# A change to a kernel

A Trainium2 kernel in raw Bass. Each change is traced through the code before it is run; then its result is given, and at the end why.

## The inputs

From the reference program:

~~~python
D_MODEL = 1024
BATCH = 1
SEQ = 1024
DEPTH = 2
N_MIXERS = 3
POOL_WINDOWS = (2, 4, 8, 16)
POOL_GROUPS = len(POOL_WINDOWS)
POOL_GROUP_DIM = D_MODEL // POOL_GROUPS
SGU_CHUNK = 128
SGU_WIDTH = D_MODEL
SGU_HEAD_DIM = 128
SGU_HEADS = SGU_WIDTH // SGU_HEAD_DIM
MLA_HEADS = 16
MLA_Q_LORA = 256
MLA_KV_LORA = 128
MLA_NOPE = 128
MLA_ROPE = 64
MLA_V = 128
ROPE_THETA = 10000.0
Q_BLOCK = 128
D_FF = 4 * D_MODEL
RMS_EPS = 1e-6
LN_EPS = 1e-5
MAX_POS_OFFSET = 4096
N_POOL_LAYERS = len(range(0, DEPTH, N_MIXERS))
N_SGU_LAYERS = len(range(1, DEPTH, N_MIXERS))
N_MLA_LAYERS = len(range(2, DEPTH, N_MIXERS))
DEPTH_2 = 1
GRID_W = 64
HEAD_DIM = 64
D_MIX = D_MODEL
A_HEADS = 8
A_KV_HEADS = 2
B_HEADS = 8
A_WIDTH = A_HEADS * HEAD_DIM
A_KV_WIDTH = A_KV_HEADS * HEAD_DIM
B_WIDTH = B_HEADS * HEAD_DIM
SPLITS = (A_WIDTH, A_KV_WIDTH, A_KV_WIDTH, A_WIDTH, B_WIDTH, B_WIDTH, B_WIDTH, B_WIDTH)
D_IN = sum(SPLITS)
AXIS_DIM = HEAD_DIM // 2
ROPE_PAIRS = AXIS_DIM // 2
def setup_inputs(seed=0):
    out = dict(first_inputs(seed))
    for name, value in second_inputs(seed + 1).items():
        if name != "x":
            out[name + "_2"] = value
    return out
def setup_inputs(seed=0):
    import zlib
    import numpy as np
    out = dict(_drawn_inputs(seed))
    spreads = {}
    factors = {'sgu_ln_g': 4.222,
     'sgu_ln_b': 8.0,
     'sgu_b_s': 2.808,
     'norm_gain_2': 8.0,
     'q_norm_a_2': 8.0,
     'k_norm_a_2': 8.0,
     'na_rpb_2': 35.89,
     'final_norm_gain_2': 7.776}
    for name, (base, spread) in spreads.items():
        noise = np.random.default_rng([zlib.crc32(name.encode()), seed]).standard_normal(out[name].shape)
        drawn = base * np.exp(spread * noise) if base else spread * noise
        out[name] = __import__('jax').numpy.asarray(drawn.astype(out[name].dtype))
    for name, factor in factors.items():
        out[name] = (out[name] * factor).astype(out[name].dtype)
    return out
~~~

## The kernel

This version passes the check below. Parts that the changes do not touch are left out, as marked.

~~~python
import concourse.bass as bass
import numpy as np
from concourse import mybir
F32 = mybir.dt.float32
F32R = mybir.dt.float32r
ALU = mybir.AluOpType
ACT = mybir.ActivationFunctionType
AX_X = mybir.AxisListType.X
P = 128
S = 1024
D = 1024
KT = D // P
NH = 2
H = S // NH
F = 4 * D
UC = 256
UNIT = KT * UC
CHUNKS = F // UC
FT = UC // P
MODS = 6 * KT
STAGES = 4
A_BANKS, D_BANKS = 2, 4
# ... lines 23 to 50 left out
STEPS = ("start opening prepare ahead split weights_lo ada mods norm pool up down values normalise_v spatial gates mix "
         "resplit spill project scale_x rotation heads v_a silu plain vals attend_start attend attend_end "
         "finish").split()
class Tally:
    def __init__(self):
        self.n = dict.fromkeys("u w c uc un a d t h b q s st n sp ada mod x g o ol r v v2 vg".split(), 0)
# ... lines 57 to 62 left out
    def add(self, **more):
        for name, k in more.items():
            self.n[name] += k
# ... lines 66 to 85 left out
def reach(eng, sem, count):
    if not isinstance(count, int) or count > 0:
        eng.wait_ge(sem, count)
def build(nc, x_in, cols_in, const_in, ada_w, pool_w, sgu_in, sgu_ws, sgu_bs, sgu_out, w1, w2,
# ... lines 90 to 104 left out
    mod = sb("mod", [P, 2, MODS])
# ... lines 106 to 109 left out
    both = sb("both", [P, 4])
# ... lines 111 to 113 left out
    X = sb("X", [P, KT, S])
# ... lines 115 to 126 left out
    SQ = sb("SQ", [P, 2, H])
# ... lines 128 to 143 left out
    PW = sb("PW", [P, UNIT], at=m_at + 32 * S)
# ... lines 145 to 149 left out
    PG = sb("PG", [P, KT, S], at=h_at)
    PF = sb("PF", [P, 16], at=m_at + 4 * H + 24 * (PAD + S) )
    acc2 = sb("acc2", [P, D], at=m_at + 28 * S)
# ... lines 153 to 191 left out
    PS_ALL = nc.alloc_psum_tensor("banks", [P, 8, H], F32)
    A, Dn, B6, B7 = PS_ALL[:, 0:2, :], PS_ALL[:, 2:6, :], PS_ALL[:, 6, :], PS_ALL[:, 7, :]
    SB_, TP, OB = PS_ALL[:, 0:4, :], PS_ALL[:, 4:6, :], PS_ALL[:, 6:8, :]
# ... lines 195 to 200 left out
    def half(hf):
        return slice(hf * H, (hf + 1) * H)
    def value_bank(c, t):
        return PS_ALL[:, ((0, 1, 3, 4, 5, 6, 7, 2), (0, 1, 3, 4, 5, 2, 0, 1))[c][t], :]
    def stats(hf):
        return (B6, A[:, 1, :])[hf]
    def pair_of(hf, v):
        return stats(hf)[:, 0:8].rearrange("p (t v) -> p v t", v=2)[:, v, :]
    def tile(order, i):
        return (i // KT, i % KT) if order == "down" else (i % 4 // 2, 2 * (i // 4) + i % 2)
# ... lines 211 to 217 stand in the diff
        return KT - 2 - n // 2 * 2 + n % 2
    def mod_columns(cc):
        return Dn[:, 0, cc * KT:cc * KT + KT] if cc < 2 else A[:, 0, cc * KT:cc * KT + KT]
    def row_bank(cc, h):
        return PS_ALL[0:1, (2, 4, 0)[cc] + h, :]
    def half_of(r):
        return r % 4 // 2 if r < 8 else r - 8
    sem = nc.alloc_semaphore
    cols_loaded, const_loaded = sem("cols_loaded"), sem("const_loaded")
# ... lines 227 to 231 left out
    d_ready, d_free = sem("d_ready"), sem("d_free")
    tb_ready = sem("tb_ready")
    ta_ready = sem("ta_ready")
    hi_done, lo_done = sem("hi_done"), sem("lo_done")
    sq_done, sum_done, stat_done = sem("square_done"), sem("sum_done"), sem("stat_done")
# ... lines 237 to 299 left out
    def walk(eng, parts):
        do = {**dict.fromkeys(STEPS, nothing), **parts}
        T = Tally()
# ... lines 303 to 305 left out
        def mods(l, cc):
            do["mods"](T, l, cc)
            T.add(mod=1)
        def split(src, kind=None):
            do["split"](T, src)
            if kind != "down":
# ... lines 312 to 318 left out
                T.stored[(T.n["o"] + i) % SLOTS] += dmas
        def step(kind, nxt, counts, *args):
            if nxt is not None:
                split(nxt, kind)
            else:
                T.n["uc"] = T.n["un"]
            do[kind](T, *args)
            if "o" in counts:
                stores(kind, *args)
# ... lines 328 to 339 stand in the diff
        do["pool"](T)
        T.add(u=21, ada=8, mod=4, w=2, c=1, b=16, g=1, d=16)
        T.n["un"] = T.n["u"]
        def mlp(l, ada_passes):
            def up(par, nxt, first=False):
                step("up", nxt, A4, par, first)
            def down(par, nxt, ahead=4):
                step("down", nxt, D16, mod[:, l, 5 * KT:6 * KT], par, ahead)
            def passes(first, count, with_ada):
                def body(i):
                    for half_pass in range(2):
# ... lines 351 to 355 left out
                        down(half_pass, src_in(w1[l], c + 2))
                    if with_ada:
                        mods(1, i)
                per = dict(u=4, uc=4, un=4, w=4, c=4, a=8, d=32, t=8, h=8)
                if with_ada:
                    per.update(u=8, uc=8, un=8, ada=4, mod=1)
                T.loop(eng, count, per, body)
            split(src_in(w1[l], 1))
            if ada_passes:
                for q in range(4):
                    ada(0, 5, q)
            do["up"](T, 0, True)
            T.add(c=1, **A4)
            if ada_passes:
                T.n["un"] = T.n["u"]
                mods(0, 5)
                passes(0, ada_passes, True)
# ... lines 373 to 379 stand in the diff
        T.add(sp=1)
        norm(2)
        split(src_values(0, 1))
        do["values"](T, 0, range(1))
        T.add(a=1)
        split(src_values(1, 0))
        do["values"](T, 0, range(1, 8))
        T.add(a=7)
        split(src_values(1, 1))
        do["values"](T, 1, range(5))
        T.add(a=5)
        split(src_in(sgu_in, 0))
        do["values"](T, 1, range(5, 8))
        T.add(a=3, c=4)
# ... lines 394 to 406 left out
        T.add(h=2 * KT)
        for j in range(4):
            step("project", src_in(sgu_out, j + 1) if j < 3 else src_in(w1[1], 0), dict(d=4),
                 j, mod[:, 1, 2 * KT:3 * KT], j == 0, 3)
        norm(3, "project")
        do["rotation"](T)
        mlp(1, 0)
        step("down", src_in(w_in2, 0), D16, mod[:, 1, 5 * KT:6 * KT], 1, 0, 4)
        do["spill"](T)
        T.add(sp=1)
        norm(4)
        ahead = [src_in(w_in2, c) for c in range(1, 13)] + [src_in(w_out2, c) for c in range(4)] + [LOADED] * 2
        for T.lead in range(2):
            do["ahead"](T, ahead[T.lead])
        T.lead = 2
# ... lines 422 to 426 left out
        T.add(c=-1)
        do["v_a"](T)
        T.add(a=2)
        do["vals"](T, 0, P, P)
        stores("vals", 0, P, P)
        T.add(c=1, d=8, o=8, ol=8)
# ... lines 433 to 453 left out
        T.add(h=2 * KT)
        for j in range(4):
            step("project", nxt(13 + j) if j < 3 else None, dict(d=4), j, ones[:, 0:KT], j == 0, 5)
        do["scale_x"](T)
        count_norm()
        T.add(x=2 * KT)
# ... lines 460 to 462 left out
    def load_head(eng, T, kind, i, e, what, ahead=0):
# ... lines 464 to 489 left out
    with block:
        @block.sync
        def _(sync):
# ... lines 493 to 501 left out
            def opening(T):
                for k in range(KT):
                    sync.dma_start(X[:, k, :], x_in[k * P:(k + 1) * P, :]).then_inc(x_loaded[k], 16)
                sync.dma_start(const[:], const_in).then_inc(const_loaded, 16)
            def pool(T):
                for u in range(21):
                    if u == 8:
                        sync.dma_start(PW[:].rearrange("p (a n) -> p a n", a=KT), src_pool).then_inc(pool_w_loaded, 16)
# ... lines 510 to 513 left out
            def spill(T):
# ... lines 515 to 517 left out
                for k in range(KT):
                    sync.wait_ge(d_free, T("d", KT + k + 1 - 16))
                    sync.dma_start(x_saved[k * P:(k + 1) * P, :], X[:, k, :]).then_inc(x_stored, 16)
            def spatial(T):
                sync.wait_ge(mod_done, T("mod"))
# ... lines 523 to 525 left out
            def resplit(T):
                sync.wait_ge(x_stored, 16 * KT * T("sp"))
                for k in range(KT):
                    sync.wait_ge(lo_done, T("h", KT + k + 1))
                    sync.dma_start(X[:, k, :], x_saved[k * P:(k + 1) * P, :]).then_inc(x_back_first if k < FT else x_back, 16)
# ... lines 531 to 539 left out
            def heads(T, what, j, nf):
                for i in range(2 * nf):
                    hf, f = i // nf, i % nf
                    hi, lo = out_slot(T, i)
                    if what == "q":
                        pairs = [(QX[s, 4 * j + 2 * f:4 * j + 2 * f + 2, :, half(hf)].rearrange("h p n -> (h p) n"), t)
                                 for s, t in enumerate((hi, lo))]
                    else:
                        pairs = [(KX[s, 2 * kv + r, :, half(hf)], t[HD * kv:HD * kv + HD])
                                 for s, t in enumerate((hi, lo)) for kv in range(2) for r in range(2)]
                    store(T, i, len(pairs), i, pairs)
            def plain(T, what, head):
                dst = QX if what == "q" else KX
                for i in range(4):
                    hf, f = i // 2, i % 2
                    hi, lo = out_slot(T, i)
                    store(T, i, 2, i, [(dst[s, head + 2 * f:head + 2 * f + 2, :, half(hf)].rearrange("h p n -> (h p) n"),
# ... lines 557 to 601 left out
            def rotation(T):
                sync.wait_ge(d_free, T("d"))
                sync.wait_ge(mod_done, T("mod"))
                sync.dma_start(rope[:], rope_in.rearrange("c p n -> p c n")).then_inc(rope_loaded, 16)
            def finish(T):
                sync.wait_ge(d_free, T("d"))
                for hf in range(NH):
                    for k in range(KT):
                        reach(sync, x_scaled, T("x", KT * hf + k + 1 - 16))
                        sync.dma_start(out[k * P:(k + 1) * P, half(hf)], X[:, k, half(hf)]).then_inc(out_done, 16)
# ... lines 612 to 617 left out
        def _(pool):
            def start(T):
                nc.gpsimd.memset(ones[:], 1.0).then_inc(set_ready, 1)
                nc.gpsimd.memset(epsc[:, 0:1], EPS).then_inc(set_ready, 1)
                nc.gpsimd.memset(epsc[:, 1:2], LN_EPS).then_inc(set_ready, 1)
                nc.gpsimd.memset(epsc[:, 2:3], EPS * EPS).then_inc(set_ready, 1)
                nc.gpsimd.memset(PH[:, :, 0:PAD], 0.0).then_inc(set_ready, 1)
                nc.gpsimd.memset(PS[:, :, 0:PAD], 0.0).then_inc(set_ready, 1)
                pool.wait_ge(set_ready, 6)
                for g in range(4):
                    reach(pool, own_window, g)
                    a, b = (ones[:, 0:1], ones[:, 1:2]) if g == 0 else (window[:, g - 1:g], window[:, g - 1:g])
# ... lines 630 to 636 stand in the diff
                if k > 1:
                    last = max(n for n in range(i) if tile(order, n)[0] == hf)
                    pool.wait_ge(sum_done, T("s", adds(order, last)))
                else:
                    reach(pool, stat_done, T("st", 2 * hf if order == "down" else 0))
                first = SQ[:, (i - 1) % 2, :] if k == 1 else acc_sum[:]
                nc.gpsimd.tensor_tensor(acc_sum[:], first, SQ[:, i % 2, :], ALU.add).then_inc(sum_done, 1)
            def constant_term():
                pool.wait_ge(const_loaded, 16)
# ... lines 646 to 651 left out
                nc.gpsimd.tensor_tensor(shift[:].rearrange("p (g d) -> p g d", d=2),
                                        mod[:, 0, 0:KT].rearrange("p (g d) -> p g d", d=2),
                                        window[:].rearrange("p (g d) -> p g d", d=1).broadcast_to([P, 4, 2]),
                                        ALU.mult).then_inc(shift_ready, 1)
            def opening(T):
                for m in range(4):
                    pool.wait_ge(sq_done, 2 * m + 2)
                    at = 2 * m % 4
                    nc.gpsimd.tensor_tensor(XSQ[:, at, :], XSQ[:, at, :], XSQ[:, at + 1, :], ALU.add).then_inc(x_paired, 1)
            def pool_step(T):
                constant_term()
                for j in range(4):
# ... lines 664 to 670 stand in the diff
                        add_squares(T, "down", i)
            def project(T, j, gate, first, then=None):
                for i in range(4 * j, 4 * j + 4):
                    add_squares(T, "project", i)
            def heads(T, what, j, nf):
                if T.n["r"] == 0:
                    pool.wait_ge(lo_done, T("h"))
                    pool.wait_ge(rope_loaded, 16)
                for i in range(2 * nf):
                    head_cos(T.n["r"] + i)
            def head_cos(r):
                pool.wait_ge(qn_done, r + 1)
                reach(pool, rf_done, r - 1)
                nc.gpsimd.tensor_tensor(COS[:, r % 2, :], QN[:, r % 2, :], rope[:, 0, half(half_of(r))],
# ... lines 685 to 711 left out
            def gated(T, g, tile):
# ... lines 713 to 716 left out
                dst = X[part, bass.ds(tile, 1), half(hf)].rearrange("p a n -> p (a n)")
# ... lines 718 to 748 left out
            walk(pool, dict(start=start, opening=opening, pool=pool_step, down=down,
                            spatial=spatial, project=project, heads=heads, attend=attend,
                            attend_end=attend_end))
        @block.scalar
        def _(act):
# ... lines 754 to 758 left out
                act.wait_ge(stage_in[s], T.fill() * 16)
                reach(act, a_ready, T("a"))
                reach(act, d_ready, T("d"))
                nc.scalar.activation(Whi[:, T.n["w"] % 2, :], stage[:, s, :], ACT.Copy).then_inc(w_hi, 1)
            def square(T, order, i, dual=False, flip=0):
                hf, k = tile(order, i)
                if i < 2:
                    reach(act, stat_done, T("st"))
                    reach(act, sum_done, T("s"))
                elif dual:
# ... lines 769 to 782 stand in the diff
                                         bias=epsc[:, 0:1]).then_inc(std1_ready, 1)
                    act.wait_ge(both_ready, hf + 1)
                source = both[:] if dual else stats(hf)[:, 0:4]
                nc.scalar.activation(std[:], source, ACT.Sqrt, scale=1.0 / D,
                                     bias=epsc[:, 2:3] if dual else epsc[:, 0:1]).then_inc(std_ready, 1)
            def norm_hi(T, which, n):
                hf, k = n // KT, n % KT
                shift = 0.0 if which == 4 else mod[:, which // 2, (which % 2) * 3 * KT + k:(which % 2) * 3 * KT + k + 1]
                act.wait_ge(tb_ready, T("b", n + 1))
                nc.scalar.activation(Hhi[:, k, half(hf)], NB[:, n % 4, :], ACT.Identity, bias=shift).then_inc(hi_done, 1)
            def completed(T, order, i, at, then):
                act.wait_ge(d_free, at)
                square(T, order, i, then == 4, 6 if then == 1 else 0)
                if order == "down":
                    if i == 10:
                        deviation(T, order, 0, then == 4)
                    if i >= 14:
                        norm_hi(T, then, i - 14)
            def opening(T):
                act.wait_ge(set_ready, 6)
                nc.scalar.activation(root[:], epsc[:, 0:1], ACT.Sqrt)
                for k in range(KT):
# ... lines 805 to 807 left out
                    nc.scalar.activation(XSQ[:, k % 4, :], X[:, k, :], ACT.Square).then_inc(sq_done, 1)
# ... lines 809 to 814 left out
            def copy_row(cc):
                act.wait_ge(row_ready, cc + 1)
                act.wait_ge(unit_done, 4 * cc + 4)
                for h in range(2):
                    nc.scalar.activation((rows[0:1, cc, half(h)] if cc < 2 else row2[0:1, 0, half(h)]),
                                         row_bank(cc, h), ACT.Copy).then_inc(row_copied, 1)
            def scaled(n):
                k = pooled_tile(n)
                act.wait_ge(po_ready, n + 1)
                nc.scalar.activation(PG[:, k, :], PO[:, k, :], ACT.Identity, scale=gain[:, 0, k:k + 1],
                                     bias=shift[:, k:k + 1]).then_inc(pooled_g, 1)
            def pool(T):
# ... lines 827 to 832 left out
                    scaled(n)
                squares_of(T, 0)
                squares_of(T, 1)
                act.wait_ge(stage_in[20 % STAGES], 16 * (20 // STAGES + 1))
                act.wait_ge(mod_done, 2)
                for h in range(2):
                    at = slice(h * UNIT // 2, (h + 1) * UNIT // 2)
                    nc.scalar.activation(Whi[:, 1, at], stage[:, 20 % STAGES, at], ACT.Copy).then_inc(w_hi, 1)
                squares_of(T, 2)
# ... lines 842 to 850 stand in the diff
                deviation(T, order, 1, which == 4)
                for n in range(3 if order == "down" else 0, 2 * KT):
                    norm_hi(T, which, n)
            def down(T, gate, par, ahead, then=None):
                if then is not None:
                    for i in range(2 * KT):
                        completed(T, "down", i, T("d", i + 1), then)
            def project(T, j, gate, first, then=None):
                if j == 0 and then is not None:
                    act.wait_ge(set_ready, 6)
                    nc.scalar.activation(root[:], epsc[:, 0:1], ACT.Sqrt)
                if then is not None:
                    for i in range(4):
                        completed(T, "project", 4 * j + i, T("d", i + 1), then)
            def up(T, par, first):
                for hf in range(NH):
                    for f in range(FT):
# ... lines 868 to 877 left out
                        nc.scalar.activation(Mhi[:, par, f, half(hf)], TA[:, i % 2, :], ACT.Copy).then_inc(hi_done, 1)
            def values(T, c, tokens):
                for n, t in enumerate(tokens):
                    act.wait_ge(a_ready, T("a", n + 1))
                    nc.scalar.activation(V[:, t, half(c)], value_bank(c, t), ACT.Gelu).then_inc(a_free, 1)
            def gates(T, j):
                for hf in range(NH):
                    for f in range(FT):
# ... lines 886 to 888 left out
                        nc.scalar.activation(X[:, j * FT + f, half(hf)], A[:, i % 2, :], ACT.Gelu).then_inc(a_free, 1)
# ... lines 890 to 901 left out
            def resplit(T):
                if T("v") > 0:
                    act.wait_ge(mixed_done, T("vg"))
                act.wait_ge(d_free, T("d"))
                act.wait_ge(a_ready, T("a"))
                for hf in range(NH):
                    for k in range(KT):
                        nc.scalar.activation(Hhi[:, k, half(hf)], X[:, k, half(hf)], ACT.Copy).then_inc(hi_done, 1)
            def scale_x(T):
                for hf in range(NH):
                    deviation(T, "project", hf)
# ... lines 913 to 934 left out
            def head_std(r):
                if r >= 0:
                    act.wait_ge(ss_ready, r + 1)
                    reach(act, hx_own, r - 1)
                    nc.scalar.activation(HR[:, r % 2, :], Dn[:, 0, 0:8], ACT.Sqrt, scale=1.0 / HD,
# ... lines 940 to 944 left out
            def plain(T, what, head):
                for i in range(4):
                    slot = slot_for(T, i)
                    act.wait_ge(d_ready, T("d", i + 1))
                    nc.scalar.activation(OH[:, slot, :], Dn[:, i, :], ACT.Copy,
# ... lines 950 to 954 left out
            def vals(T, head, at, n):
                for i in range(QT):
                    slot = slot_for(T, i)
                    act.wait_ge(d_ready, T("d", i + 1))
                    nc.scalar.activation(OH[:, slot, 0:n], Dn[:, i % 4, 0:n], ACT.Copy).then_inc(out_hi, 1)
            def silu(T, j):
                for i in range(4):
# ... lines 962 to 964 left out
                    nc.scalar.activation(X[:, j * FT + f, half(hf)], A[:, i % 2, :], ACT.Silu).then_inc(a_free, 1)
# ... lines 966 to 1000 left out
            walk(act, dict(start=start, prepare=prepare, v_a=v_a, split=split, opening=opening,
                           norm=norm, pool=pool, up=up, down=down, values=values, gates=gates,
                           normalise_v=normalise_v, resplit=resplit, project=project, scale_x=scale_x, heads=heads,
                           vals=vals, silu=silu, plain=plain, attend=attend, attend_end=attend_end))
        @block.vector
        def _(dve):
# ... lines 1007 to 1013 left out
            def ada(T, l, cc, q, into=None):
                s = T.n["u"] % STAGES
                total = acc if into is None else into
                if q == 0 and into is None:
                    reach(dve, ada_sum, T("mod"))
# ... lines 1019 to 1030 left out
            def mods(T, l, cc):
                dve.wait_ge(ada_sum, T("mod", 1))
                b = COLS[f"ada_b{l}"][0]
                sums_of = mod_columns(cc) if T.n["mod"] in (2, 3) else B6[:, 0:KT]
                nc.vector.tensor_tensor(mod[:, l, bass.ds(cc * KT, KT)], sums_of,
                                        cols[:, bass.ds(cc * KT + b, KT)], ALU.add).then_inc(mod_done, 1)
# ... lines 1037 to 1044 left out
            def make_gain(T, which):
                if which == 4:
# ... lines 1047 to 1052 left out
                l, sc = which // 2, (which % 2) * 3 * KT + KT
                dve.wait_ge(mod_done, T("mod"))
                nc.vector.scalar_tensor_tensor(out=gain[:, which, :], in0=mod[:, l, sc:sc + KT], scalar=1.0,
                                               in1=col(("mix_g", "mlp_g")[which % 2] + str(l)), op0=ALU.add,
                                               op1=ALU.mult).then_inc(gain_ready, 1)
            def invert(T, hf, dual=False):
                if dual:
                    dve.wait_ge(stat_done, T("st", complete("down", hf)))
# ... lines 1061 to 1076 left out
            def normed(n):
                k = pooled_tile(n)
                for hf, bank in enumerate((B7, B6)):
# ... lines 1080 to 1082 left out
                    nc.vector.scalar_tensor_tensor(out=PH[:, n % 2, PAD + hf * H:PAD + (hf + 1) * H],
                                                   in0=X[:, k, half(hf)], scalar=0.5 if k < 2 else 1.0, in1=bank,
                                                   op0=ALU.mult, op1=ALU.mult).then_inc(tb_ready, 1)
            def pooled_pair(n):
                k, x = pooled_tile(n), PH[:, n % 2]
                dve.wait_ge(tb_ready, 2 * n + 2)
# ... lines 1089 to 1091 left out
            def pooled(n):
# ... lines 1093 to 1095 left out
                dve.wait_ge(tb_ready, 2 * n + 2)
# ... lines 1097 to 1107 left out
            def first_mods(count, *columns):
                dve.wait_ge(ada_sum, count)
                for cc in columns:
                    at = slice(cc * KT, (cc + 1) * KT)
                    ins = nc.vector.tensor_tensor(mod[:, 0, at], mod_columns(cc), col("ada_b0")[:, at], ALU.add)
                ins.then_inc(mod_done, 1)
            def pool(T):
                for n in range(6):
                    normed(n)
                    pooled(n)
                    if n == 4:
                        first_mods(1, 0, 1)
                        T.add(mod=1)
                        make_gain(T, 0)
                        T.add(mod=-1)
                for n in (6, 7):
                    normed(n)
                    pooled_pair(n)
                T.add(u=12)
                for q in range(4):
                    ada(T, 0, 3, q, acc)
                    T.add(u=1, ada=1)
                first_mods(2, 2)
                dve.wait_ge(mod_done, 2)
                chained(nc.vector.tensor_tensor(pg[:], mod[:, 0, 2 * KT:3 * KT], col("pool_scale"), ALU.mult))
                add_pooled(0)
# ... lines 1134 to 1142 stand in the diff
                                        ALU.subtract).then_inc(unit_done, 1)
                T.add(mod=2)
                mods(T, 0, 3)
                add_pooled(3)
                T.add(mod=1)
                mods(T, 0, 4)
                T.add(u=-20, ada=-8, mod=-3)
            def add_pooled(j):
# ... lines 1151 to 1157 stand in the diff
                dve.wait_ge(hi_done, T("h", i + 1))
                nc.vector.tensor_tensor(out_lo, TA[:, i % 2, :], out_hi.bitcast(F32),
                                        ALU.subtract).then_inc(lo_done, 1)
            def norm_scaled(T, which, n):
                hf, k = n // KT, n % KT
                if k == 0:
                    dve.wait_ge(rstd_ready, T("n", hf + 1))
                dve.wait_ge(gain_ready, T("g", 1))
                reach(dve, lo_done, T("h", n - 3))
                nc.vector.scalar_tensor_tensor(out=NB[:, n % 4, :], in0=X[:, k, half(hf)],
                                               scalar=gain[:, which, k:k + 1], in1=(B7, Dn[:, 0, :])[hf],
                                               op0=ALU.mult, op1=ALU.mult).then_inc(tb_ready, 1)
            def norm_lo(T, which, n):
                hf, k = n // KT, n % KT
                shift = 0.0 if which == 4 else mod[:, which // 2, (which % 2) * 3 * KT + k:(which % 2) * 3 * KT + k + 1]
                dve.wait_ge(hi_done, T("h", n + 1))
                nc.vector.scalar_tensor_tensor(out=Hlo[:, k, half(hf)], in0=NB[:, n % 4, :], scalar=shift,
                                               in1=Hhi[:, k, half(hf)].bitcast(F32), op0=ALU.add,
                                               op1=ALU.subtract).then_inc(lo_done, 1)
            def completed(T, i, then):
                if i == 0:
                    make_gain(T, then)
                if i == 11:
                    invert(T, 0, then == 4)
                if i >= 13:
                    norm_scaled(T, then, i - 13)
                if i >= 15:
                    norm_lo(T, then, i - 15)
            def norm(T, which, order):
                begun = 3 if order == "down" else 0
                if not begun:
                    make_gain(T, which)
                    invert(T, 0)
                for n in range(begun, 2 * KT + 2):
                    if n == begun + 2:
                        invert(T, 1, which == 4)
                    if n < 2 * KT:
                        norm_scaled(T, which, n)
                    if n >= 2:
                        norm_lo(T, which, n - 2)
            def up(T, par, first):
                for hf in range(NH):
                    for f in range(FT):
                        split_lo(T, hf * FT + f, Mlo[:, par, f, half(hf)], Mhi[:, par, f, half(hf)])
            def add_to_x(T, gate, then, split_at=()):
                for hf in range(NH):
                    for k in range(KT):
# ... lines 1205 to 1209 left out
                        reach(dve, d_free, T("d", i - 15))
                        nc.vector.scalar_tensor_tensor(out=X[:, k, half(hf)], in0=Dn[:, i % D_BANKS, :],
                                                       scalar=gate[:, k:k + 1], in1=X[:, k, half(hf)],
                                                       op0=ALU.mult, op1=ALU.add).then_inc(d_free, 1)
                        if then is not None:
                            completed(T, i, then)
            def down(T, gate, par, ahead, then=None):
                add_to_x(T, gate, then, split_at=(4, 6))
            def values(T, c, tokens):
                for n, t in enumerate(tokens):
                    dve.wait_ge(a_free, T("a", n + 1))
                    nc.vector.bn_stats(bstat[:, t, c, :], V[:, t, half(c)]).then_inc(bs_own, 1)
# ... lines 1222 to 1249 left out
            def mix(T, j):
                for h in range(2):
                    head = 2 * j + h
                    for hf in range(NH):
# ... lines 1254 to 1257 left out
                        bank = Dn[:, i % D_BANKS, :]
# ... lines 1259 to 1262 left out
                        nc.vector.tensor_tensor(X[:, head, half(hf)], bank, X[:, head, half(hf)],
                                                ALU.mult).then_inc(d_free, 1)
            def resplit(T):
                for hf in range(NH):
                    if T("sp") == 2:
                        first_rstd(T, hf)
                    for k in range(KT):
                        dve.wait_ge(hi_done, T("h", hf * KT + k + 1))
                        nc.vector.tensor_tensor(Hlo[:, k, half(hf)], X[:, k, half(hf)],
                                                Hhi[:, k, half(hf)].bitcast(F32), ALU.subtract).then_inc(lo_done, 1)
# ... lines 1273 to 1275 left out
            def rescale(T, j):
                for i in range(4):
                    hf, k = i // 2, FT * j + i % 2
                    dve.wait_ge(r1_ready, hf + 1)
                    nc.vector.scalar_tensor_tensor(out=X[:, k, half(hf)], in0=X[:, k, half(hf)],
                                                   scalar=col("final_g")[:, k:k + 1], in1=A[:, hf, :],
                                                   op0=ALU.mult, op1=ALU.mult).then_inc(x_rescaled, 1)
            def project(T, j, gate, first, then=None):
# ... lines 1284 to 1290 left out
                for i in range(4):
                    hf, k = i // 2, FT * j + i % 2
                    dve.wait_ge(d_ready, T("d", i + 1))
                    nc.vector.scalar_tensor_tensor(out=X[:, k, half(hf)], in0=Dn[:, i, :], scalar=gate[:, k:k + 1],
                                                   in1=X[:, k, half(hf)], op0=ALU.mult, op1=ALU.add).then_inc(d_free, 1)
# ... lines 1296 to 1329 left out
            def head_rope(T, r, hf, i):
                if r >= 0:
                    dve.wait_ge(rot_ready, r + 1)
                    chained(nc.vector.tensor_tensor(RT[:, 1, :], B7, rope[:, 1, half(hf)], ALU.mult))
# ... lines 1334 to 1340 left out
            def plain(T, what, head):
                for i in range(4):
                    slot = (T.n["o"] + i) % SLOTS
                    dve.wait_ge(out_hi, T("o", i + 1))
                    nc.vector.scalar_tensor_tensor(out=OL[:, slot, :], in0=Dn[:, i, :],
                                                   scalar=HD ** -0.5 if what == "q" else 1.0,
                                                   in1=OH[:, slot, :].bitcast(F32), op0=ALU.mult,
                                                   op1=ALU.subtract).then_inc(d_free, 1)
                    out_lo_too(T, i, slot)
            def out_lo_too(T, i, slot):
                dve.wait_ge(d_free, T("d", i + 1))
                nc.vector.tensor_copy(OL[:, slot, 0:1], OL[:, slot, 0:1].bitcast(F32)).then_inc(out_lo, 1)
            def vals(T, head, at, n):
                for i in range(QT):
                    slot = (T.n["o"] + i) % SLOTS
                    dve.wait_ge(out_hi, T("o", i + 1))
                    nc.vector.tensor_tensor(OL[:, slot, 0:n], Dn[:, i % 4, 0:n], OH[:, slot, 0:n].bitcast(F32),
                                            ALU.subtract).then_inc(d_free, 1)
# ... lines 1359 to 1421 left out
            def scale_x(T):
                invert(T, 0)
                for hf in range(NH):
                    dve.wait_ge(rstd_ready, T("n", hf + 1))
                    for k in range(KT):
                        if hf == 0 and k == 4:
                            invert(T, 1)
                        nc.vector.scalar_tensor_tensor(out=X[:, k, half(hf)], in0=X[:, k, half(hf)],
                                                       scalar=col("final2")[:, k:k + 1], in1=(B7, Dn[:, 0, :])[hf],
                                                       op0=ALU.mult, op1=ALU.mult).then_inc(x_scaled, 1)
            walk(dve, dict(start=start, prepare=prepare, ada=ada, mods=mods, weights_lo=weights_lo,
                           opening=opening, norm=norm, pool=pool, up=up, down=down, values=values,
                           normalise_v=normalise_v, mix=mix, resplit=resplit, project=project, scale_x=scale_x,
                           heads=heads, vals=vals, plain=plain, attend=attend, attend_end=attend_end))
        @block.tensor
        def _(pe):
# ... lines 1438 to 1449 left out
            def mods(T, l, cc, total=None):
                pe.wait_ge(unit_done, T("u"))
                reach(pe, mod_done, T("mod"))
                sums_of = mod_columns(cc) if T.n["mod"] in (2, 3) else B6[:, 0:KT]
                for j in range(KT):
                    ins = nc.tensor.matmul(sums_of[:, j:j + 1], (acc if total is None else total)[:, j * P:(j + 1) * P], ones[:, 0:1],
                                           start=True, stop=True)
                ins.then_inc(ada_sum, 1)
            def stat(T, hf, squares, start, stop, weights=None):
                rhs = ones[:, 0:1] if weights is None else weights
                n = rhs.shape[-1]
                for t in range(4):
                    ins = nc.tensor.matmul(stats(hf)[:, n * t:n * t + n], squares[:, t * P:(t + 1) * P], rhs,
                                           start=start and t == 0, stop=stop and t == 3)
                ins.then_inc(stat_done, 1)
            def first_seven(T, order, hf):
                pe.wait_ge(sum_done, T("s", adds(order, complete(order, hf) - 1)))
                stat(T, hf, sums(order, hf), True, False)
            def eighth(T, order, hf):
                i = complete(order, hf) - 1
                pe.wait_ge(sq_done, T("q", i + 1))
                stat(T, hf, SQ[:, i % 2, :], False, True)
            def both_stats(T, i):
                hf, k = tile("down", i)
                pe.wait_ge(sq_done, T("q", i + 1))
                pe.wait_ge(g_sq_ready, 2)
                stat(T, hf, SQ[:, i % 2, :], k == 0, k == KT - 1, g_sq[:, k, :])
# ... lines 1477 to 1486 left out
            def completed(T, i, then):
                if i == 2:
                    reach(pe, mod_done, T("mod"))
                    reach(pe, std_ready, T("n"))
                if then == 4 and i >= 2:
                    both_stats(T, i - 2)
                elif i == 9:
                    first_seven(T, "down", 0)
                elif i == 10:
                    eighth(T, "down", 0)
                if i == 12:
                    reach(pe, tb_ready, T("b"))
                    spread(T, 0, B7)
# ... lines 1500 to 1533 left out
                    for t in range(4):
                        ins = nc.tensor.matmul(bank[:, t * P:(t + 1) * P], std1[:, hf, t:t + 1].broadcast_to([P, P]),
                                               con("ident"), start=True, stop=True)
                    ins.then_inc(x_spread, 1)
                for u in range(9):
                    ada_rows(u)
                turn_rows(0)
                turn_rows(1).then_inc(ada_sum, 1)
            def norm(T, which, order):
# ... lines 1543 to 1552 stand in the diff
            def pool_group(T, j):
# ... lines 1554 to 1575 stand in the diff
                pe.wait_ge(pool_w_loaded, 16)
                pe.wait_ge(mod_done, 1)
                pool_group(T, 0)
                turn_rows(2).then_inc(ada_sum, 1)
                pool_group(T, 1)
                T.add(u=16, mod=2)
                mods(T, 0, 3)
# ... lines 1583 to 1588 stand in the diff
                    for f in range(FT):
                        i = hf * FT + f
                        reach(pe, a_free, T("a", i - A_BANKS + 1))
                        for k in range(KT):
                            if first and f == 0:
                                pe.wait_ge(lo_done, T("h", hf * KT + k + 1 - 2 * KT))
                            ins = product(A[:, i % A_BANKS, :], weights(T, k * UC + f * P),
                                          (Hhi[:, k, half(hf)], Hlo[:, k, half(hf)]), k == 0, k == KT - 1)
                        ins.then_inc(a_ready, 1)
            def down(T, gate, par, ahead, then=None):
                pe.wait_ge(unit_done, T("uc"))
                for hf in range(NH):
                    for k in range(KT):
                        i = hf * KT + k
                        reach(pe, d_free, T("d", i - D_BANKS + 1))
                        for f in range(FT):
                            if i == 0:
                                pe.wait_ge(lo_done, T("h", -ahead))
                            ins = product(Dn[:, i % D_BANKS, :], weights(T, f * D + k * P),
                                          (Mhi[:, par, f, half(hf)], Mlo[:, par, f, half(hf)]), f == 0, f == FT - 1)
                        ins.then_inc(d_ready, 1)
                        if then is not None:
                            completed(T, i, then)
# ... lines 1612 to 1634 left out
            def value_part(T, c, kh, tokens, slot, k_first=False):
                ks = range(4 * kh, 4 * kh + 4)
                for t, k in [(t, k) for k in ks for t in tokens] if k_first else [(t, k) for t in tokens for k in ks]:
                    if k == 0:
                        if c == 0 and t == 6:
                            pe.wait_ge(tb_ready, T("b", -KT))
                        if c == 0 and t == 7:
                            pe.wait_ge(tb_ready, T("b"))
# ... lines 1643 to 1652 left out
            def mix(T, j):
                for h in range(2):
                    pe.wait_ge(lo_done, T("h", 2 * h - 2))
                    for hf in range(NH):
                        i = 2 * h + hf
                        reach(pe, d_free, T("d", i - D_BANKS + 1))
                        for n in range(4):
                            ins = product(Dn[:, i, n * P:(n + 1) * P], (Vhi[:, h, 4 * hf + n, :], Vlo[:, h, 4 * hf + n, :]),
# ... lines 1661 to 1665 left out
            def project(T, j, gate, first, then=None):
                pe.wait_ge(unit_done, T("uc"))
                for i in range(4):
# ... lines 1669 to 1671 left out
                    reach(pe, d_free, T("d", i - D_BANKS + 1))
                    for k in range(KT):
                        if first and f == 0:
                            pe.wait_ge(lo_done, T("h", hf * KT + k + 1 - 2 * KT))
                        ins = product(Dn[:, i, :], weights(T, k * UC + f * P),
                                      (Hhi[:, k, half(hf)], Hlo[:, k, half(hf)]), k == 0, k == KT - 1)
                    ins.then_inc(d_ready, 1)
                    if then is not None and 4 * j + i == 14:
# ... lines 1680 to 1683 left out
                        first_seven(T, "project", 0)
                    if then is not None and 4 * j + i == 15:
                        eighth(T, "project", 0)
            def scale_x(T):
                first_seven(T, "project", 1)
                eighth(T, "project", 1)
                pe.wait_ge(os_done, T("vg"))
                spread(T, 0, B7)
                spread(T, 1, Dn[:, 0, :])
            def heads(T, what, j, nf):
                pe.wait_ge(unit_done, T("uc"))
                for i in range(2 * nf):
                    hf, f, r = i // nf, i % nf, T.n["r"] + i
                    reach(pe, a_free, T("a", i - A_BANKS + 1))
                    for k in range(KT):
                        if r == 0 or (r == 2):
                            pe.wait_ge(lo_done, T("h", hf * KT + k + 1 - 2 * KT))
                        ins = product(A[:, i % A_BANKS, :], weights(T, k * UC + f * P),
                                      (Hhi[:, k, half(hf)], Hlo[:, k, half(hf)]), k == 0, k == KT - 1)
# ... lines 1703 to 1713 left out
            def head_sum(T, r):
                if r >= 0:
                    pe.wait_ge(a_free, r + 1 + T.n["a"] - T.n["r"])
                    if r == 0:
                        pe.wait_ge(tb_ready, T("b"))
                    reach(pe, sd_done, r)
                    for t in range(4):
                        ins = nc.tensor.matmul(Dn[:, 0, 2 * t:2 * t + 2], TB[:, r % 2, t * P:(t + 1) * P],
# ... lines 1722 to 1736 left out
            def plain(T, what, head):
                project(T, 0, None, False)
            def v_a(T):
                for hf in range(NH):
                    reach(pe, a_free, T("a", hf - A_BANKS + 1))
                    for k in range(KT):
                        ins = product(A[:, hf, :], weights(T, k * UC + P),
                                      (Hhi[:, k, half(hf)], Hlo[:, k, half(hf)]), k == 0, k == KT - 1)
                    ins.then_inc(a_ready, 1)
            def vals(T, head, at, n):
                pe.wait_ge(unit_done, T("uc"))
                c = T.n["c"] % 2
                for i in range(QT):
                    reach(pe, d_free, T("d", i - D_BANKS + 1))
                    if n == P:
# ... lines 1752 to 1754 left out
                        nc.tensor.transpose(Dn[:, i % D_BANKS, 0:P], VF[:, i // 4, i % 4 * P:(i % 4 + 1) * P],
                                            con("ident")).then_inc(d_ready, 1)
                        continue
                    tok, bank = slice(i * P, (i + 1) * P), Dn[:, i % D_BANKS, 0:n]
# ... lines 1759 to 1813 left out
            def attend_start(T):
                pe.wait_ge(a_free, T("a"))
                pe.wait_ge(d_free, T("d"))
# ... lines 1817 to 1821 left out
            walk(pe, dict(start=start, v_a=v_a, ada=ada, mods=mods, opening=opening, norm=norm,
                          pool=pool, up=up, down=down, spatial=spatial, values=values, gates=up, mix=mix,
                          project=project, scale_x=scale_x, heads=heads, vals=vals,
# ... lines 1825 to 1856 left out
    both = np.concatenate([full.reshape(P, -1), inner.reshape(P, -1)], axis=1)
# ... lines 1858 to 1891 left out
~~~

## The check

Each version is built for the chip and then run in the instruction-level simulator with its race detector on. The run must end, and the outputs must be finite and agree with the reference within bounds. A version can fail by a data race, a semaphore race, a deadlock, NaN or inf, wrong values, a read of memory that it has not written, or a refusal by the build. The simulator fills memory that was never written with NaN and refuses most reads of bytes that still belong to an earlier tile. The race detector takes semaphore waits and drains, with what follows from them, as order. Queue order serves between TensorE's matmuls and transposes, except in the row-tile case below; on another engine it does not order a compute instruction's write after an earlier compute instruction's read, whatever the distance. It also counts as data races, when nothing orders them, two engines on one PSUM bank and 32-partition quadrant, reads included; two matmuls from different row tiles of one tiling mode into one bank and quadrant; and two Pool instructions in which different Q7 cores both read or both write the same 16 partitions, the cores being counted from each operand's start partition. A wait on an engine's compute instruction covers its earlier compute instructions. Most reads of SBUF or PSUM bytes last written under another tensor's name are refused, padding included.

## Change 1, to the kernel above

~~~diff
--- before.py
+++ after.py
@@ -211,7 +211,11 @@
     def sums(order, hf):
         return SUM if order == "down" or hf == 0 else SUM2
     def adds(order, i):
-        return sum(1 <= tile(order, n)[1] < KT - 1 for n in range(i + 1))
+        return sum(1 <= tile(order, n)[1] < summed(order) for n in range(i + 1))
+    def summed(order):
+        return KT - 2 if order == "pooled" else KT - 1
+    def pooled_bank(n):
+        return PS_ALL[:, (2, 3, 4, 5, 7, 6, 1)[n % 7], :]
     def complete(order, hf):
         return KT * (hf + 1) if order == "down" else 14 + 2 * hf
     def pooled_tile(n):
@@ -328,12 +332,13 @@
             T.add(c=1, **counts)
         def norm(which, order="down"):
             do["norm"](T, which, order)
-            count_norm(which == 4)
+            count_norm(which == 4, order)
             T.add(b=16, h=16, g=1)
         A4 = dict(a=4, t=4, h=4)
         D16 = dict(d=16)
-        def count_norm(dual=False):
-            T.add(q=2 * KT, s=0 if dual else 12, st=2 * KT if dual else 4, n=2)
+        def count_norm(dual=False, order="down"):
+            T.add(q=2 * KT, s=0 if dual else adds(order, 2 * KT - 1),
+                  st=2 * KT if dual else 6 if order == "pooled" else 4, n=2)
         do["start"](T)
         do["opening"](T)
         T.add(q=KT)
@@ -373,7 +378,7 @@
             passes(ada_passes, CHUNKS // 2 - 1 - ada_passes, False)
             up(1, src_w2(l, CHUNKS - 2))
             down(0, src_w2(l, CHUNKS - 1))
-        norm(1, "project")
+        norm(1, "pooled")
         mlp(0, 6)
         step("down", src_values(0, 0), D16, mod[:, 0, 5 * KT:6 * KT], 1, 0, 2)
         do["spill"](T)
@@ -630,7 +635,7 @@
                     nc.gpsimd.tensor_tensor(window[:, g:g + 1], a, b, ALU.add).then_inc(own_window, 1)
             def add_squares(T, order, i):
                 hf, k = tile(order, i)
-                if not 1 <= k < KT - 1:
+                if not 1 <= k < summed(order):
                     return
                 acc_sum = sums(order, hf)
                 pool.wait_ge(sq_done, T("q", i + 1))
@@ -664,7 +669,7 @@
                     squares_of(T, j)
             def squares_of(T, j):
                 for i in range(4 * j, 4 * j + 4):
-                    add_squares(T, "project", i)
+                    add_squares(T, "pooled", i)
             def down(T, gate, par, ahead, then=None):
                 if then not in (None, 4):
                     for i in range(2 * KT):
@@ -769,14 +774,14 @@
                     act.wait_ge(stat_done, T("st", i - 1))
                 else:
                     last_hf, last_k = tile(order, i - 2)
-                    if last_k == KT - 1:
-                        act.wait_ge(stat_done, T("st", 2 * last_hf + 2))
+                    if last_k >= summed(order):
+                        act.wait_ge(stat_done, T("st", 3 * last_hf + last_k - 4 if order == "pooled" else 2 * last_hf + 2))
                     else:
                         act.wait_ge(sum_done, T("s", adds(order, i - 1 if last_k == 0 else i - 2)))
                 nc.scalar.activation(SQ[:, i % 2, :], X[:, k ^ flip, half(hf)], ACT.Square).then_inc(sq_done, 1)
             def deviation(T, order, hf, dual=False):
                 act.wait_ge(set_ready, 6)
-                act.wait_ge(stat_done, T("st", complete(order, hf) if dual else 2 * hf + 2))
+                act.wait_ge(stat_done, T("st", complete(order, hf) if dual else (3 if order == "pooled" else 2) * (hf + 1)))
                 reach(act, rstd_own, T("n", hf))
                 if dual:
                     nc.scalar.activation(std1[:, hf, :], pair_of(hf, 0), ACT.Sqrt, scale=1.0 / D,
@@ -842,9 +847,9 @@
                 squares_of(T, 3)
             def squares_of(T, j):
                 for i in range(4 * j, 4 * j + 4):
-                    completed(T, "project", i, i + 1, 1)
+                    completed(T, "pooled", i, i + 1, 1)
             def norm(T, which, order):
-                if order == "project":
+                if order != "down":
                     deviation(T, order, 0)
                 else:
                     norm_hi(T, which, 2)
@@ -1134,9 +1139,8 @@
                 for q in range(4):
                     ada(T, 0, 4, q, acc2)
                     T.add(u=1, ada=1)
-                    if q == 1:
-                        add_pooled(1)
-                add_pooled(2)
+                    if q in (1, 2):
+                        add_pooled(q)
                 dve.wait_ge(unit_done, 20)
                 dve.wait_ge(w_hi, 2)
                 nc.vector.tensor_tensor(Wlo[:, 1, :], stage[:, 20 % STAGES, :], Whi[:, 1, :].bitcast(F32),
@@ -1151,7 +1155,7 @@
                 for i in range(4 * j, 4 * j + 4):
                     hf, k = i % 4 // 2, KT - 2 - 2 * j + i % 2
                     dve.wait_ge(d_ready, i + 1)
-                    nc.vector.scalar_tensor_tensor(out=X[:, k, half(hf)], in0=Dn[:, i % D_BANKS, :],
+                    nc.vector.scalar_tensor_tensor(out=X[:, k, half(hf)], in0=pooled_bank(i),
                                                    scalar=pg[:, k:k + 1], in1=X[:, k, half(hf)],
                                                    op0=ALU.mult, op1=ALU.add).then_inc(d_free, 1)
             def split_lo(T, i, out_lo, out_hi):
@@ -1543,10 +1547,12 @@
                 if which == 4:
                     both_stats(T, 14)
                     both_stats(T, 15)
+                elif order == "pooled":
+                    pooled_stats(T, 1)
                 else:
                     first_seven(T, order, 1)
                     eighth(T, order, 1)
-                if order == "project":
+                if order != "down":
                     pe.wait_ge(tb_ready, T("b"))
                     spread(T, 0, B7)
                 spread(T, 1, Dn[:, 0, :])
@@ -1554,22 +1560,21 @@
                 g = 3 - j
                 for i in range(4):
                     hf, d, n = i // 2, i % 2, 4 * j + i
-                    reach(pe, d_free, n - D_BANKS + 1)
+                    reach(pe, d_free, n - 6)
+                    if n == 4:
+                        pe.wait_ge(tb_ready, 2 * KT)
                     for kk in range(2):
                         pe.wait_ge(pooled_g, 2 * j + kk + 1)
                         w = (2 * g + kk) * 2 * P + d * P
-                        ins = nc.tensor.matmul(Dn[:, i, :], PW[:, w:w + P], PG[:, 2 * g + kk, half(hf)],
+                        ins = nc.tensor.matmul(pooled_bank(n), PW[:, w:w + P], PG[:, 2 * g + kk, half(hf)],
                                                start=kk == 0, stop=kk == 1)
                     ins.then_inc(d_ready, 1)
-                    if n == 13:
-                        T.add(u=20, mod=3)
-                        mods(T, 0, 4, acc2)
-                        T.add(u=-20, mod=-3)
-                    if n == 14:
-                        pe.wait_ge(tb_ready, 2 * KT)
-                        first_seven(T, "project", 0)
-                    if n == 15:
-                        eighth(T, "project", 0)
+            def pooled_stats(T, hf):
+                pe.wait_ge(sum_done, T("s", adds("pooled", 9 + 2 * hf)))
+                stat(T, hf, sums("pooled", hf), True, False)
+                for i in (12 + 2 * hf, 13 + 2 * hf):
+                    pe.wait_ge(sq_done, T("q", i + 1))
+                    stat(T, hf, SQ[:, i % 2, :], False, i % 2 == 1)
             def pool(T):
                 for u in (9, 10, 11):
                     ada_rows(u)
@@ -1583,6 +1588,10 @@
                 T.add(u=-16, mod=-2)
                 pool_group(T, 2)
                 pool_group(T, 3)
+                T.add(u=20, mod=3)
+                mods(T, 0, 4, acc2)
+                T.add(u=-20, mod=-3)
+                pooled_stats(T, 0)
             def up(T, par, first=False):
                 pe.wait_ge(unit_done, T("uc"))
                 for hf in range(NH):
~~~

### Trace

**Step 1, the hunks in order.**
- `adds` now counts `1 <= k < summed(order)`, and `summed("pooled")` is 6. `pooled_bank(n)` gives banks 2,3,4,5,7,6,1 by `n % 7`.
- `norm` and `count_norm` take the order; `s` becomes `adds(order, 15)`, and `st` is 6 for "pooled".
- The first `norm(1, ...)` uses "pooled".
- Pool: `add_squares` bounds k by `summed`, and `squares_of` passes "pooled".
- ACT: `square` and `deviation` change their `stat_done` counts, and two callers change order.
- DVE: `add_pooled(2)` moves up behind q == 2 of the `acc2` units, and `add_pooled` reads `pooled_bank(i)`.
- PE: `norm` calls `pooled_stats(T, 1)`. `pool_group` writes `pooled_bank(n)`, waits `d_free` n-6, and waits `tb_ready` 16 at n == 4. `mods(0, 4, acc2)` and the hf 0 statistics move behind `pool_group(3)`.

**Step 2, the bank map.** For n = 0..15 the banks are 2,3,4,5,7,6,1,2,3,4,5,7,6,1,2,3. So n = 5 and 12 use bank 6 (`B6`), n = 4 and 11 use bank 7 (`B7`), and n = 6 and 13 use bank 1 (`A[:, 1, :]`). Also `stats(0)` is bank 6 and `stats(1)` is bank 1.

**Step 3, reuse within the ring.** Is a bank rewritten before DVE has read it? n = 7 rewrites bank 2 of n = 0 and waits `d_free` 1. n = 12 rewrites bank 6 of n = 5 and waits 6; n = 15 waits 9, the read of n = 8. `reach(pe, d_free, n - 6)` is exact for the ring.

**Step 4, first entry into banks 7, 6 and 1.** Banks 7 and 6 are read by `normed` as `(B7, B6)`, which increments `tb_ready` once per half, 16 in all. `pe.wait_ge(tb_ready, 2 * KT)` at n == 4 covers all of them. `normed(7)` on DVE comes before `add_pooled(0)` and needs no product among its printed lines. Bank 1 was `row_bank(2, 1)`; ACT copies it out, and `turn_rows(2)` lies before `pool_group(1)`. The wait inside `turn_rows` is left out, so that one is not judged. Bank 2 held `mod_columns(0)` and `(1)`, read by `first_mods(1, 0, 1)`; `pe.wait_ge(mod_done, 1)` precedes group 0.

**Step 5, progress.** Can DVE and PE hold each other? DVE reaches `add_pooled(0)` after `first_mods(2, 2)`, which needs `ada_sum` 2 from `turn_rows(2)`, issued before group 1. PE's first wait on `d_free` is at n = 7, for 1, and group 0 is ready by then. `mods(0, 3)` waits `mod_done` 2, which DVE gives before `add_pooled(0)`. `add_pooled(2)` needs `d_ready` 12, from group 2 behind that. DVE's `mods(T, 0, 3)` raises `mod_done` to 3 before `add_pooled(3)`, and PE's moved `mods(0, 4)` wants 3. `add_pooled(3)` wants `d_ready` 16, all issued before that `mods`. No cycle shows.

**Step 6, the sum and square counts.** `tile("pooled", i)` gives k 0,1 for i = 0..3, k 2,3 for 4..7, k 4,5 for 8..11 and k 6,7 for 12..15, with hf 0 on i%4 in (0,1). `adds("pooled", 9)` counts n = 1,3,4,5,6,7,8,9: 8. `adds(11)` = 10 is the total. ACT at i = 2 waits `adds(1)` = 1. At i = 14, last_k = 6 and hf 0 give `st` 2, the sum and the k = 6 statistic; i = 15 gives 3. `deviation` asks 3 and 6. The counts agree with three `stat` calls per half.

**Step 7, the hf 0 statistics in bank 6.** Does the first `stat` of `pooled_stats(T, 0)` come after DVE's last read of a product in bank 6? That product is n = 12: `pooled_bank(12)` is bank 6, read by `add_pooled(3)` at i = 12 with `in0=pooled_bank(i)`, after which `d_free` becomes 13.

PE's order is: n = 12..15 with `d_free` waits 6,7,8,9, then `mods(0, 4, acc2)`, then `pe.wait_ge(sum_done, T("s", adds("pooled", 9 + 2 * hf)))`, then `stat(T, hf, sums("pooled", hf), True, False)` into `stats(0)[:, 0:4]`, bank 6.

Waits tested one by one:
- `sum_done` 8 is Pool's addition for i = 9. It waits for the square of i = 9, and ACT issues that behind `act.wait_ge(d_free, at)` with at = 10. This orders DVE's reads only up to i = 9.
- `mods` waits `unit_done` 20 and `mod_done` 3. `mod_done` 3 is DVE's `mods(T, 0, 3)`, which stands just before `add_pooled(3)`. This orders reads up to i = 11.
- The waits that do reach i = 12 are `sq_done` for squares 12 and 13, since ACT's square of 12 stands behind `d_free` 13. They are in the loop below the first `stat`, so its four matmuls are already issued.

Nothing therefore orders the write of bank 6 after DVE's read of n = 12. Both proceed from the same event, `mod_done` 3: DVE starts `add_pooled(3)` while PE runs eight small matmuls and then `stat`.

**Step 8, what that means on the machine.** The Trainium skill's PSUM page says two engines on one bank and quadrant at once collide, even with disjoint columns. Here the columns overlap too: the statistics take columns 0..3 of a bank whose 512 columns DVE reads, on all 128 partitions. If the write landed first, those columns of X would be wrong as well. The absence of a wait is a matter of the program's order and does not depend on timing.

**Step 9, the remaining places.** `pooled_stats(T, 1)` writes bank 1, which held n = 13. PE has by then passed `sq_done` for square 13, behind `d_free` 14, so that bank is closed. `spread(T, 0, B7)` touches bank 7 last used by n = 11, and `spread(T, 1, Dn[:, 0, :])` bank 2 last used by n = 14; the statistics of squares 14 and 15 in hf 1 imply `d_free` 16. `mods(0, 4)` writes `mod_columns(4)`, bank 0, outside the ring; its `mod_done` 3 wait covers DVE's read of the earlier sums there.

**Step 10, weighing.** One fault stands: the first statistic of half 0 writes bank 6 with no order after the vector read of product 12. It is present on every schedule, and no earlier fault or cycle was found. Wrong values could follow on some timings, but the race detector should speak first. The forecast is a data race on PSUM bank 6 between TensorE and VectorE.

Verdict before the run: it fails with a data race (chance of passing: 4 in 100).

### Result

The version failed with a data race.

~~~text
PsumBankConflict: PSUM bank conflict (core 0): PE WRITE(banks) and the earlier DVE READ(banks) both use PSUM bank 6, partitions 0-31, and nothing orders them: the earlier instruction is DVE instruction #94 and engine PE is only synchronized with DVE instructions through #93.
Prior Instruction I-4791 : DVE TensorScalarPtr wait:S[d_ready]>=13 out=[dt.float32@X_63_set:[[8192, 128], [1, 512]]] in=[dt.float32@banks_set+3072:[[4096, 128], [1, 512]], dt.float32@pg_57_set:[[8, 128], [1, 1]], dt.float32@X_63_set:[[8192, 128], [1, 512]]] op0=AluOpType.mult reverse0=False op1=AluOpType.add reverse1=False apply_transpose=False is_tensor_scalar_addr=False is_scalar_tensor_tensor=True is_tensor_tensor_scan=False negate_second_output=False  update:S[d_free]++1
Current Instruction I-8631 :  PE Matmult wait:S[sum_done]>=8 out=[dt.float32@banks_set+3072:[[4096, 128], [1, 1]]] in=[dt.float32@ones_51_set:[[128, 128], [1, 1]], dt.float32@SUM_75_set:[[512, 128], [1, 128]]] start_tensor_calc=True stop_tensor_calc=False tile_size=(128, 128) tile_position=(0, 0) 
~~~

## Trying a fix

Step 7 found it: the matmul behind `sum_done` 8 writes bank 6, while the DVE instruction #94 behind `d_ready` 13 reads product 12 there, PE knowing only #93. The first `stat` needs `d_free` 13; the same line gives bank 1 its 14.

~~~diff
--- before.py
+++ after.py
@@ -1571,4 +1571,5 @@
                     ins.then_inc(d_ready, 1)
             def pooled_stats(T, hf):
+                pe.wait_ge(d_free, 13 + hf)
                 pe.wait_ge(sum_done, T("s", adds("pooled", 9 + 2 * hf)))
                 stat(T, hf, sums("pooled", hf), True, False)
~~~

`d_free` 13 is the increment of the very read that conflicts, so the first statistic now follows it. No cycle arises: product 12 is issued before, and `add_pooled(3)` needs `mods(0, 3)` and `d_ready` only. For half 1, `d_free` 14 already follows from `sq_done`. The counts of three `stat` calls per half agree. What remains is a second fault in left-out lines, such as the row copies or the inversion; passing is likely. Chance of passing: 86 in 100.

The patched version passed the check.

The run confirms that a wait on `d_free` 13 before the first statistic closes the fault without a cycle; nothing was run on a chip. The patch cures it and gives up only the unsafe overlap. The 14 for half 1 adds no order, since `sq_done` already implied it. The forecast's "only" is false: `dve.wait_ge(unit_done, 20)` and `dve.wait_ge(w_hi, 2)` also stand before `add_pooled(3)`.

## Why change 1 failed

Two engines may not share a PSUM bank and quadrant unordered: the check states it, and so does the Trainium skill's PSUM page. Before the change the products used only `Dn`, banks 2 to 5, so the statistics' bank held none. A chip is exposed too: overlapping accesses raise a collision error and can return wrong reads, and the statistics also overwrite columns 0 to 3.

The trace in hindsight. The forecast was right, and step 7 decided it: the waits that reach product 12 come after the first `stat`. Step 4 left the wait inside `turn_rows` unjudged because its lines are left out. The patched version passes with bank 1 still used by product 6, which fits that doubt being harmless. The closures of steps 5 and 6 also fit that pass.

To carry over. When PSUM products are spread over more banks, find the last product in each bank and quadrant that later matmuls reuse, and check that a wait before the first of those matmuls, not a later one, covers the product's read.
